# A change to a kernel

A Trainium2 kernel in raw Bass. Each change is traced through the code before it is run; then its result is given, and at the end why.

## The inputs

From the reference program:

~~~python
D_MODEL = 1024
BATCH = 1
SEQ = 256
DEPTH = 2
N_A_LAYERS = DEPTH // 2
N_B_LAYERS = DEPTH - N_A_LAYERS
NSA_HEADS = 16
NSA_KV_HEADS = 4
NSA_GROUP = NSA_HEADS // NSA_KV_HEADS
HEAD_DIM = 64
CMP_BLOCK = 32
CMP_STRIDE = 16
SEL_BLOCK = 64
SEL_TOP_N = 16
WINDOW = 512
PHI_HIDDEN = 256
NSA_Q_W = NSA_HEADS * HEAD_DIM
NSA_KV_W = NSA_KV_HEADS * HEAD_DIM
NSA_IN_W = NSA_Q_W + 6 * NSA_KV_W + 3 * NSA_HEADS
DIFF_HEADS = 8
DIFF_QK_DIM = 64
DIFF_V_DIM = 128
DIFF_Q_W = DIFF_HEADS * 2 * DIFF_QK_DIM
DIFF_V_W = DIFF_HEADS * DIFF_V_DIM
ROT_DIM = HEAD_DIM // 4
ROPE_THETA = 500000.0
FFN_DIM = 2752
CONV_WIDTH = 3
Q_BLOCK = 128
EPS = 1e-6
NEG = -1e30
FORCE = 1e4
kernel_name = "yoco_nsa_diffattn_convglu_trunk"
_drawn_inputs = setup_inputs
def setup_inputs(seed: int = 0) -> dict:
    key = jax.random.key(seed)
    ks = jax.random.split(key, 24)
    f32 = jnp.float32
    def nrm(k, shape, fan):
        return jax.random.normal(k, shape, f32) * (fan ** -0.5)
    def gain(k, shape):
        return 1.0 + 0.02 * jax.random.normal(k, shape, f32)
    NA, NB = N_A_LAYERS, N_B_LAYERS
    return {
        "x": jax.random.normal(ks[0], (BATCH, SEQ, D_MODEL), f32),
        "attn_norm_g": gain(ks[1], (DEPTH, D_MODEL)),
        "ffn_norm_g": gain(ks[2], (DEPTH, D_MODEL)),
        "nsa_w_in": nrm(ks[3], (NA, D_MODEL, NSA_IN_W), D_MODEL),
        "nsa_w_out": nrm(ks[4], (NA, NSA_Q_W, D_MODEL), NSA_Q_W),
        "nsa_phi_pe": 0.1 * jax.random.normal(ks[5], (NA, 2, CMP_BLOCK, HEAD_DIM), f32),
        "nsa_phi_w1": nrm(ks[6], (NA, 2, CMP_BLOCK * HEAD_DIM, PHI_HIDDEN), CMP_BLOCK * HEAD_DIM),
        "nsa_phi_b1": 0.02 * jax.random.normal(ks[7], (NA, 2, PHI_HIDDEN), f32),
        "nsa_phi_w2": nrm(ks[8], (NA, 2, PHI_HIDDEN, HEAD_DIM), PHI_HIDDEN),
        "kv_norm_g": gain(ks[9], (D_MODEL,)),
        "kv_w": nrm(ks[10], (D_MODEL, DIFF_Q_W + DIFF_V_W), D_MODEL),
        "diff_w_q": nrm(ks[11], (NB, D_MODEL, DIFF_Q_W), D_MODEL),
        "diff_lambda": 0.1 * jax.random.normal(ks[12], (NB, 4, DIFF_QK_DIM), f32),
        "diff_subln_g": gain(ks[13], (NB, DIFF_V_DIM)),
        "diff_w_out": nrm(ks[14], (NB, DIFF_V_W, D_MODEL), DIFF_V_W),
        "ffn_w_in": nrm(ks[15], (DEPTH, D_MODEL, 2 * FFN_DIM), D_MODEL),
        "ffn_conv_w": nrm(ks[16], (DEPTH, CONV_WIDTH, 2 * FFN_DIM), CONV_WIDTH),
        "ffn_conv_b": 0.02 * jax.random.normal(ks[17], (DEPTH, 2 * FFN_DIM), f32),
        "ffn_w_out": nrm(ks[18], (DEPTH, FFN_DIM, D_MODEL), FFN_DIM),
        "final_norm_g": gain(ks[19], (D_MODEL,)),
    }
def setup_inputs(seed=0):
    import zlib
    import numpy as np
    out = dict(_drawn_inputs(seed))
    spreads = {}
    factors = {'attn_norm_g': 3.997,
     'nsa_phi_b1': 5.357,
     'kv_norm_g': 4.29,
     'diff_subln_g': 22.225,
     'final_norm_g': 8.031,
     'ffn_norm_g': 2.855,
     'ffn_conv_b': 3.061}
    for name, (base, spread) in spreads.items():
        noise = np.random.default_rng([zlib.crc32(name.encode()), seed]).standard_normal(out[name].shape)
        drawn = base * np.exp(spread * noise) if base else spread * noise
        out[name] = jnp.asarray(drawn.astype(out[name].dtype))
    for name, factor in factors.items():
        out[name] = (out[name] * factor).astype(out[name].dtype)
    return out
~~~

## The kernel

This version passes the check below. Parts that the changes do not touch are left out, as marked.

~~~python
import math
from contextlib import ExitStack
import numpy as np
import concourse.bass as bass
from concourse import mybir
F32 = mybir.dt.float32
F32R = mybir.dt.float32r
BF16 = mybir.dt.bfloat16
I32 = mybir.dt.int32
ALU = mybir.AluOpType
ACT = mybir.ActivationFunctionType
AX = mybir.AxisListType
P = 128
D, S = 1024, 256
TT = S // P
# ... lines 16 to 23 left out
FFN = 2752
NJ = -(-FFN // P)
LAM_INIT = 0.8 - 0.6 * math.exp(-0.3)
LAM_OUT = 1 - LAM_INIT
EPS = 1e-6
# ... lines 29 to 31 left out
GROUPS = [("cmp", 2 * KV_W), ("q", 6 * HD), ("q", 5 * HD), ("q", 5 * HD + 3 * HEADS), ("k", 2 * KV_W), ("v", 2 * KV_W)]
Q_HEAD0 = [0, 0, 6, 11]
Q_HEADS = [0, 6, 5, 5]
NG = len(GROUPS)
# ... lines 36 to 41 left out
C_KV, N_KV = C_F0 + NJ, 8
# ... lines 43 to 45 left out
C_END = C_F1 + NJ
# ... lines 47 to 57 left out
NCOL = O_B1 + 2 * PHI
def width_of(s):
    return 4 * GROUPS[s // 2][1] if s < N_A else W
def stage_of(s):
    return s if s < C_WO else s + N_PHI
def is_ffn(s):
# ... lines 64 to 72 stand in the diff
hid_pre hid_z hid_z2 hid_w hid_y hid_t hid_ready hidT_bank hidT_ready kcmp_bank kcmp_ready vcmp_bank vcmp_ready
cmp_scores cmp_masked cmp_max cmp_shift cmp_exp cmp_sum cmp_recip cmp_gate cmp_valid cmp_p cmpT_bank cmpT_ready
scores smax negmax probs recip factor scaled_p pT_bank pT_act pT_dve oT_bank oT_act oT_hi oT_lo
x_new u_bank conv0 gate1 val1 gate2 val2 silu prod a_hi a_lo
dk_bank dk_act dk_dve dq_bank dq_done dv_done
# ... lines 78 to 85 stand in the diff
        sem = {n: ctx.enter_context(nc.semaphore(n)) for n in SEMS}
        stage_full = [sem["stage0_full"], sem["stage1_full"]]
        stage_out_full = [sem["stage_out0_full"], sem["stage_out1_full"]]
        x = sb("x", [P, TT, D])
        cols = sb("cols", [P, NCOL])
        ident = sb("ident", [P, P])
        identb = sb("identb", [P, P], BF16)
# ... lines 93 to 97 left out
        wout_hi = sb("wout_hi", [P, 2, D], F32R)
        wout_lo = sb("wout_lo", [P, 2, D], F32R)
# ... lines 100 to 113 left out
        stat = sb("stat", [P, 660])
# ... lines 115 to 142 left out
        vcmp = tokB_flat.rearrange("p (h d) -> p h d", h=HEADS)
        xs = tokB_flat.rearrange("p (t c) -> p t c", t=TT)
        o_tok = tokB_flat.rearrange("p (t h d) -> p t h d", t=TT, h=DH)
        final_g = tokA_flat[:, 0:D]
        vals_nsa = vals[:, :, :].rearrange("p t (y g u d) -> p t y g u d", y=2, g=KVH, u=2)
# ... lines 148 to 153 stand in the diff
        den = stat[:, 136:200].rearrange("p (u c) -> p u c", c=4)
        rec = stat[:, 200:264].rearrange("p (u c) -> p u c", c=4)
        fac = stat[:, 264:328].rearrange("p (u c) -> p u c", c=4)
        cmx = stat[:, 328:360].rearrange("p (t h) -> p t h", t=TT)
        csum = stat[:, 360:392].rearrange("p (t h) -> p t h", t=TT)
        crec = stat[:, 392:424].rearrange("p (t h) -> p t h", t=TT)
        cfac = stat[:, 424:456].rearrange("p (t h) -> p t h", t=TT)
        gz = stat[:, 456:552].rearrange("p (t c) -> p t c", t=TT)
        lam2 = stat[:, 552:554]
        lame = stat[:, 554:556]
        neg_lam = stat[:, 556:557]
        sq_sub = stat[:, 560:576]
        ms_sub = stat[:, 576:592]
        rstd_sub = stat[:, 592:608]
        newton_sub = stat[:, 628:644]
# ... lines 169 to 178 left out
        def _(sp):
            for t in range(TT):
                sp.dma_start(x[:, t, :], a_x[t]).then_inc(sem["x_in"], 16)
            sp.dma_start(ident[:, :], a_ident).then_inc(sem["ident_in"], 16)
            sp.dma_start(cols[:, 0:O_PE], a_cols[:, 0:O_PE]).then_inc(sem["gains_in"], 16)
            def load(n, dst, src, prev_s, prev_phi):
                if prev_s is not None:
                    sp.wait_ge(sem["in_lo"], prev_s + 1)
                if prev_phi is not None:
                    sp.wait_ge(sem["phi_used"], prev_phi + 1)
                sp.dma_start(dst, src).then_inc(stage_full[n % 2], 16)
            def load_main(s, src, width):
                n = stage_of(s)
                prev_phi = n - 2 - N_A if C_WO <= s < C_WO + 2 else None
                prev_s = s - 2 if s >= 2 and prev_phi is None else None
                load(n, stage[:, n % 2, 0:width], src, prev_s, prev_phi)
            for s in range(N_A):
                w4 = width_of(s)
# ... lines 197 to 203 stand in the diff
            for i in range(N_WO):
                load_main(C_WO + i, a_wo[i], W)
            ffn_in = a_ffn_in.rearrange("l j p c -> (l j) p c")
            ffn_out = a_ffn_out.rearrange("l j p c -> (l j) p c")
            def load_ffn(layer, first):
                f0 = layer * NJ
                for j in range(2):
                    load_main(first + j, a_ffn_in[layer, j], W)
                    if layer:
                        sp.wait_ge(sem["conv_params"], f0 + j - 1)
                    sp.dma_start(stage_out[:, j, :], a_ffn_out[layer, j]).then_inc(stage_out_full[j], 16)
                with sp.Fori(f0, f0 + NJ - 3, 2) as n:
                    for b in range(2):
                        sp.wait_ge(sem["in_lo"], n + (first - f0 + b + 1))
                        sp.dma_start(stage[:, b, :], ffn_in[2 + b:][n]).then_inc(stage_full[b], 16)
                        sp.wait_ge(sem["conv_params"], n + (b + 1))
                        sp.dma_start(stage_out[:, b, :], ffn_out[2 + b:][n]).then_inc(stage_out_full[b], 16)
            load_ffn(0, C_F0)
            for i in range(N_KV):
                load_main(C_KV + i, a_kv[i], W)
            for i in range(N_DQ):
                load_main(C_DQ + i, a_dq[i], W)
            for i in range(N_DO):
                load_main(C_DO + i, a_do[i], W)
            sp.wait_ge(sem["dk_bank"], 4)
# ... lines 229 to 235 stand in the diff
        def _(pe_):
            mm = pe_.matmul
            cmask2 = cmask[:, :].unsqueeze(1).to_broadcast([P, 2, P])
            def three(out, xh, xl, wh, wl, start, stop):
                mm(out, xh, wh, start=start, stop=False)
# ... lines 241 to 245 left out
            def xT(inst, src, waits):
                for b in range(4):
                    waits(b)
                    for kk in range(2):
                        for t in range(TT):
                            k = 2 * b + kk
                            last = pe_.transpose(free_banks[b][:, (kk * TT + t) * P:(kk * TT + t + 1) * P],
                                                 src[:, t, k * P:(k + 1) * P], ident[:, :])
                    last.then_inc(sem["xT_bank"], 1)
            def project(s0, h_hi, h_lo, out, width, k_tiles, h_waits=None, between=None):
                for half in range(2):
# ... lines 257 to 260 left out
                    for k in range(k_tiles):
                        kk = half * k_tiles + k
                        if h_waits is not None:
                            pe_.wait_ge(sem["xT_hi"], h_waits + kk + 1)
                            pe_.wait_ge(sem["xT_lo"], h_waits + kk + 1)
# ... lines 266 to 268 left out
                    last.then_inc(sem["in_used"], 1)
                    if half == 0 and between is not None:
                        between()
            def out_project(s0, h_hi, h_lo, h_waits, per_chunk, between=None):
                for c in range(4):
# ... lines 274 to 277 left out
                    for t in range(TT):
# ... lines 279 to 284 left out
                        if c == 3 and t == 0:
                            last.then_inc(sem["y0_ready"], 1)
                    last.then_inc(sem["in_used"], 1)
                    if between is not None:
                        between(c)
            def ffn(layer, first):
                f0 = layer * NJ
                def up(j, b, h_waits=None):
# ... lines 293 to 295 left out
                    for g in range(2):
                        for k in range(KT):
                            if h_waits is not None and g == 0:
                                pe_.wait_ge(sem["xT_hi"], h_waits + max(k + 1, 2))
                                pe_.wait_ge(sem["xT_lo"], h_waits + max(k + 1, 2))
# ... lines 301 to 307 left out
                    last.then_inc(sem["in_used"], 1)
                def down(j, b, start, stop):
                    pe_.wait_ge(sem["a_lo"], j + (f0 + 1))
                    pe_.wait_ge(sem["out_lo"], j + (f0 + 1))
                    for t in range(TT):
# ... lines 313 to 315 left out
                        if stop and t == 0:
                            last.then_inc(sem["y0_ready"], 1)
                    last.then_inc(sem["out_used"], 1)
# ... lines 319 to 328 left out
            pe_.wait_ge(sem["ident_in"], 16)
# ... lines 330 to 344 left out
            def wait_x(b):
                if b == 0:
                    pe_.wait_ge(sem["x_in"], 16 * TT)
            xT(0, x, wait_x)
            for g, (kind, width) in enumerate(GROUPS):
# ... lines 350 to 354 left out
                if g == 1:
                    pe_.wait_ge(sem["proj_act"], 1)
                    perm = ident[:, :].rearrange("p (u r) -> p r u", r=2)
# ... lines 358 to 368 left out
            for pr in range(2):
                pe_.wait_ge(sem["qT_act"], 4)
                pe_.wait_ge(sem["qT_dve"], 4)
                for y in range(2):
                    for t in range(TT):
                        last = pe_.transpose(psT[:, pr, (y * TT + t) * P:(y * TT + t + 1) * P],
                                             k_tok[:, t, 4 * y + 2 * pr:4 * y + 2 * pr + 2, :].rearrange("p h d -> p (h d)"), ident[:, :])
# ... lines 376 to 382 stand in the diff
                g, t, m2 = UNITS[u]
                m, nk = 2 * g + m2, (t + 1) * P
                if u < 2:
                    pe_.wait_ge(sem["proj_act"], NG - 1 + u)
                    pe_.wait_ge(sem["proj_dve"], NG - 1 + u)
# ... lines 388 to 390 left out
                for e in range(2):
# ... lines 392 to 394 left out
                    last = mm(bank[:, :, t * P:nk], identb[:, :], cmask2, start=False, stop=True)
# ... lines 396 to 433 left out
            for v in range(2):
                for half in range(2):
# ... lines 436 to 441 left out
                    last.then_inc(sem["phi_used"], 1)
# ... lines 443 to 487 left out
            def wait_scaled(n):
                def f(b):
                    pe_.wait_ge(sem["scaled_dve" if b < 2 else "scaled_act"], TT * n)
                return f
            xT(1, xs, wait_scaled(1))
            ffn(0, C_F0)
            def wait_x1(b):
                if b == 0:
                    pe_.wait_ge(sem["x_new"], 2 * TT)
# ... lines 497 to 507 left out
            for g in range(6):
                if g >= 2:
                    pe_.wait_ge(sem["proj_act"], NG + g - 1)
                    pe_.wait_ge(sem["proj_dve"], NG + g - 1)
# ... lines 512 to 514 left out
                if g == 3:
                    pe_.wait_ge(sem["rope_done"], 4 + 2)
                    pe_.wait_ge(sem["xT_hi"], 4 * KT)
                    pe_.wait_ge(sem["xT_lo"], 4 * KT)
# ... lines 519 to 526 left out
            pe_.wait_ge(sem["proj_act"], NG + 6)
            pe_.wait_ge(sem["proj_dve"], NG + 6)
# ... lines 529 to 582 left out
            xT(3, xs, wait_scaled(2))
            ffn(1, C_F1)
        @block.gpsimd
        def _(pool):
            for s in (C_WO, C_WO + 1):
                n = stage_of(s)
                pool.wait_ge(stage_full[n % 2], 16 * (n // 2 + 1))
                pool.wait_ge(sem["in_used"], s - 1)
# ... lines 591 to 599 left out
        def _(act):
            def split(s, halves=(0, 1)):
                n, w = stage_of(s), width_of(s)
                act.wait_ge(stage_full[n % 2], 16 * (n // 2 + 1))
                if s >= 2:
                    act.wait_ge(sem["in_used"], s - 1)
                for h in halves:
                    cs = slice(h * w // 2, (h + 1) * w // 2)
                    act.activation(win_hi[:, s % 2, cs], stage[:, n % 2, cs], ACT.Copy).then_inc(sem["in_hi"], 1)
            def h_hi(dst, off, inst, lo_done=0, ks=range(KT)):
                for k in ks:
                    if k % 2 == 0:
                        act.wait_ge(sem["xT_bank"], 4 * inst + k // 2 + 1)
                        if lo_done:
# ... lines 614 to 625 stand in the diff
            def x_in(t):
                act.wait_ge(sem["x_in"], 16 * TT)
            def x_new(n):
                def f(t):
                    act.wait_ge(sem["x_new"], TT * n + t + 1)
                return f
            def ffn(layer, first, normalise):
                f0 = layer * NJ
                def split_in(j, b, h):
                    slot = (first + b) % 2
                    if h == 0:
                        act.wait_ge(stage_full[slot], 8 * j + (16 * (stage_of(first + b) // 2 + 1) - 8 * b))
                        act.wait_ge(sem["in_used"], j + (first - 1))
                    act.activation(win_hi[:, slot, h * W // 2:(h + 1) * W // 2], stage[:, slot, h * W // 2:(h + 1) * W // 2],
                                   ACT.Copy).then_inc(sem["in_hi"], 1)
                def split_out(j, b, wait=True):
                    act.wait_ge(stage_out_full[b], 8 * j + (8 * f0 + 16 - 8 * b))
                    if wait:
                        act.wait_ge(sem["out_used"], j + (f0 - 1))
                    act.activation(wout_hi[:, b, :], stage_out[:, b, 0:D], ACT.Copy).then_inc(sem["out_hi"], 1)
                def step(j, b, split_next=True, split_wout=True, late=False):
# ... lines 647 to 649 left out
                    for g in range(2):
                        if g == 1:
                            act.wait_ge(sem["in_used"], j + (first + 1))
                        act.activation(conv[:, b, g, :], (psT, psO)[g][:, b, 0:S], ACT.Identity,
                                       bias=prm[:, b, 4 * g + 3:4 * g + 4], scale=prm[:, b, 4 * g + 2:4 * g + 3]).then_inc(sem["conv0"], 1)
# ... lines 655 to 661 left out
                    if not (isinstance(j, int) and j + f0 < 2):
                        act.wait_ge(sem["out_used"], j + (f0 - 1))
                    act.activation(act_hi[:, b, :], prod[:, b, :], ACT.Copy).then_inc(sem["a_hi"], 1)
# ... lines 665 to 675 left out
                split_in(1, 1, 1)
                step(0, 0)
                step(1, 1)
                with act.Fori(0, NJ // 2 - 2) as i:
                    for b in range(2):
# ... lines 681 to 686 stand in the diff
            h_hi(hA_hi, O_AG, 0, ks=range(4, KT))
            split(1)
            norm(0, x_in)
            for c in range(N_A):
                if c % 2 and c < N_A - 1:
                    g = c // 2
                    kind, width = GROUPS[g]
                    if g == 0:
                        act.wait_ge(sem["rstd"], 1)
                    act.wait_ge(sem["in_used"], c + 1)
                    for t in range(TT):
                        bank = psA[:, 2 * (g % 2) + t, :]
                        r = rstd[:, t:t + 1]
                        if kind == "cmp":
                            last = act.activation(kvc[:, t, :], bank, ACT.Copy, scale=r)
                        if kind == "q":
                            nh, h0 = Q_HEADS[g], Q_HEAD0[g]
                            if g == 3:
                                act.activation(gz[:, t, :], bank[:, nh * HD:width], ACT.Copy, scale=r).then_inc(sem["gate_z"], 1)
                            last = act.activation(tokA[:, t, h0:h0 + nh, :], bank[:, 0:nh * HD].rearrange("p (h d) -> p h d", d=HD),
                                                  ACT.Copy, scale=r)
                        if kind == "k":
                            last = act.activation(k_tok[:, t, :, :], bank.rearrange("p (h d) -> p h d", d=HD), ACT.Copy, scale=r)
                    last.then_inc(sem["proj_act"], 1)
                    if g == 3:
                        act.wait_ge(sem["gate_z"], 2)
                        act.activation(gz, gz, ACT.Exp, scale=-1.0).then_inc(sem["gate_e"], 1)
                if c + 2 < N_A:
                    split(c + 2)
                if c == 3:
                    for v in range(2):
                        act.wait_ge(sem["pair_T"], v + 1)
                        for r in range(2):
                            act.activation(pairs[r * 64:r * 64 + 64, v, 0:KVH:2, :].rearrange("p h (t u) -> p h t u", t=TT),
                                           psT[0:64, v, :].rearrange("p (h t r u) -> p r h t u", h=2, t=TT, r=2)[:, r],
                                           ACT.Copy).then_inc(sem["pair_act"], 1)
                if c in (9, 10):
                    for i in range(4 * (c - 9), 4 * (c - 9) + 4, 2):
                        act.wait_ge(sem["qT_bank"], i + 1)
                        act.activation(qT[:, i:i + 2, :].rearrange("p m q -> p (m q)"), free_banks[i % 4], ACT.Copy).then_inc(sem["qT_act"], 1)
            act.wait_ge(sem["zero"], 3)
            for pr in range(2):
                act.wait_ge(sem["kT_bank"], pr + 1)
                for e in range(2):
                    act.activation(keysT[e * 64:e * 64 + 64, e, 2 * pr * 512:(2 * pr + 1) * 512], psT[0:64, pr, :],
                                   ACT.Copy).then_inc(sem["kT_act"], 1)
            act.wait_ge(sem["in_used"], N_A)
            act.activation(vals_nsa[:, 1, :, :, :, :].rearrange("p y g u d -> p (y g) u d"),
                           psA[:, 3, :].rearrange("p (h d) -> p h d", d=HD).unsqueeze(2).to_broadcast([P, 8, 2, HD]),
                           ACT.Copy, scale=rstd[:, 1:2]).then_inc(sem["proj_act"], 1)
# ... lines 737 to 749 left out
            def nsa_rest(u):
# ... lines 751 to 755 left out
                act.activation(pT[:, (u // 2) % 2, 0:2 * nb, 2 * m2, :], psT[:, 0, 0:2 * nb * P].rearrange("p (i q) -> p i q", q=P),
                               ACT.Copy).then_inc(sem["pT_act"], 1)
            def oT_hi(w):
                g, t = w // TT, w % TT
                act.wait_ge(sem["oT_bank"], w + 1)
                for e in range(2):
                    act.activation(hB_hi[e * 64:e * 64 + 64, 2 * g:2 * g + 2, t * P:(t + 1) * P],
                                   psO[e * 64:e * 64 + 64, w % 2, :].rearrange("p (m e q) -> p e m q", m=2, e=2)[:, e],
                                   ACT.Copy).then_inc(sem["oT_hi"], 1)
# ... lines 765 to 768 left out
            act.activation(hid_b, hid_a, ACT.Tanh, scale=math.sqrt(2 / math.pi)).then_inc(sem["hid_t"], 1)
# ... lines 770 to 772 left out
            act.activation(hidT.rearrange("p t c -> p (t c)"), psO[:, 1, 0:128], ACT.Copy, scale=0.5).then_inc(sem["hidT_ready"], 1)
            act.activation(hidTv.rearrange("p t g r c -> p (t g) r c"),
                           psO[:, 1, 128:256].rearrange("p (x c) -> p x c", c=CP).unsqueeze(2).to_broadcast([P, 2 * KVH, 8, CP]),
                           ACT.Copy, scale=0.5).then_inc(sem["hidT_ready"], 1)
            act.wait_ge(sem["kcmp_bank"], 1)
            for e in range(2):
                act.activation(kcT[e * 64:e * 64 + 64, e, :, :].rearrange("p g c -> p (g c)"), psO[e * 64:e * 64 + 64, 0, 0:64],
                               ACT.Copy).then_inc(sem["kcmp_ready"], 1)
            exps(3, 1, "", free_nsa)
            act.wait_ge(sem["cmp_shift"], 1)
            act.activation(cmp_p, cmp_s, ACT.Exp, scale=SCALE).then_inc(sem["cmp_exp"], 1)
            for u in range(2, NU):
                nsa_rest(u)
                if u == 3:
                    act.wait_ge(sem["cmpT_bank"], 1)
                    act.activation(cmp_pT.rearrange("p t b q -> p (t b q)"), psO[:, 1, :], ACT.Copy).then_inc(sem["cmpT_ready"], 1)
# ... lines 789 to 800 left out
            act.wait_ge(sem["rstd"], 3)
            for c in range(12):
                g = c // 2
                if c % 2:
                    act.wait_ge(sem["in_used"], C_KV + c + 1)
# ... lines 806 to 815 left out
                if c == 7:
                    for i in range(4):
                        act.wait_ge(sem["dk_bank"], i + 1)
                        act.activation(keysT[0:64, 0, i * 512:(i + 1) * 512], free_banks[i][0:64, :], ACT.Copy).then_inc(sem["dk_act"], 1)
# ... lines 820 to 822 left out
            for i in range(0, 4):
                act.wait_ge(sem["dq_bank"], i + 1)
                act.activation(qrT[:, 2 * i:2 * i + 2, :].rearrange("p m q -> p (m q)"), free_banks[i], ACT.Copy).then_inc(sem["dq_done"], 1)
# ... lines 826 to 844 left out
            head_squares(ND - 1)
            for b in range(4):
                if b == 3:
                    split(C_DO + 2)
                act.wait_ge(sem["oT2_bank"], b + 1)
                act.activation(hB_hi[:, 2 * b:2 * b + 2, :].rearrange("p m q -> p (m q)"), free_banks[b], ACT.Copy,
# ... lines 851 to 857 stand in the diff
            def split(s, halves=(0, 1)):
                n, w = stage_of(s), width_of(s)
                for h in halves:
                    cs = slice(h * w // 2, (h + 1) * w // 2)
                    dve.wait_ge(sem["in_hi"], 2 * s + h + 1)
                    last = dve.tensor_tensor(win_lo[:, s % 2, cs], stage[:, n % 2, cs], win_hi[:, s % 2, cs].bitcast(F32), sub)
                if 1 in halves:
                    last.then_inc(sem["in_lo"], 1)
            n_hi = [0]
            n_newton = [0]
            n_y = [0]
            def h_lo(dst, src_hi, off, inst, ks=range(KT)):
                for k in ks:
                    n_hi[0] += 1
# ... lines 872 to 881 stand in the diff
                    dve.scalar_tensor_tensor(t, out, -0.5, out, ALU.mult, ALU.mult).then_inc(sem["newton"], 1)
                    newton_done()
                    dve.tensor_tensor(t, t, m, ALU.mult).then_inc(sem["newton"], 1)
                    newton_done()
                    dve.scalar_tensor_tensor(out, t, 1.5, out, ALU.add, ALU.mult).then_inc(sem["newton" if it < 2 else out_sem], 1)
# ... lines 887 to 893 stand in the diff
            def rope(src, dst, nh):
                n_rope[0] += 1
                half = ROT // 2
                t1, t2 = rope_t[:, 0, :, 0:nh, :], rope_t[:, 1, :, 0:nh, :]
                c = cosv.unsqueeze(2).to_broadcast([P, TT, nh, ROT])
                dve.tensor_tensor(t1, src[:, :, :, 0:ROT], c, ALU.mult).then_inc(sem["rope_t1"], 1)
                for a in range(2):
                    sn = sinv[:, :, a * half:(a + 1) * half].unsqueeze(2).to_broadcast([P, TT, nh, half])
                    dve.tensor_tensor(t2[:, :, :, a * half:(a + 1) * half], src[:, :, :, (1 - a) * half:(2 - a) * half], sn,
                                      ALU.mult).then_inc(sem["rope_t2"], 1)
                dve.wait_ge(sem["rope_t1"], n_rope[0])
# ... lines 905 to 911 stand in the diff
                        dve.wait_ge(sem["y0_ready"], n_y[0])
# ... lines 913 to 921 stand in the diff
                f0 = layer * NJ
                def split_in(j, b, h):
                    slot = (first + b) % 2
                    dve.wait_ge(sem["in_hi"], 2 * j + (2 * first + h + 1))
                    cs = slice(h * W // 2, (h + 1) * W // 2)
# ... lines 927 to 929 left out
                def split_out(j, b):
                    dve.wait_ge(sem["out_hi"], j + (f0 + 1))
                    dve.tensor_tensor(wout_lo[:, b, :], stage_out[:, b, 0:D], wout_hi[:, b, :].bitcast(F32), sub).then_inc(sem["out_lo"], 1)
                    dve.tensor_copy(prm[:, b, :], stage_out[:, b, D:OW]).then_inc(sem["conv_params"], 1)
                def tap(j, b, g, k, wait, done):
                    wait()
                    dve.scalar_tensor_tensor(conv[:, b, g, k:S], (psT, psO)[g][:, b, 0:S - k], prm[:, b, 4 * g + 2 - k:4 * g + 3 - k],
                                             conv[:, b, g, k:S], ALU.mult, ALU.add).then_inc(sem[done], 1)
                def step(j, b, split_next=True, split_wout=True):
# ... lines 939 to 946 left out
                    dve.tensor_tensor(prod[:, b, :], silu[:, b, :], conv[:, b, 1, :], ALU.mult).then_inc(sem["prod"], 1)
# ... lines 948 to 960 left out
                with dve.Fori(0, NJ // 2 - 1) as i:
                    for b in range(2):
                        step(2 * i + b, b)
                step(NJ - 2, 0, layer == 0)
                step(NJ - 1, 1, False, False)
            dve.memset(keysT[64:128, 0, :], 0.0).then_inc(sem["zero"], 1)
            dve.memset(keysT[0:64, 1, :], 0.0).then_inc(sem["zero"], 1)
            dve.wait_ge(sem["gains_in"], 16)
# ... lines 969 to 978 stand in the diff
                if c % 2 and kind != "v":
                    dve.wait_ge(sem["in_used"], c + 1)
                    if kind == "q":
                        nh, h0 = Q_HEADS[g], Q_HEAD0[g]
                        dve.wait_ge(sem["proj_act"], g + 1)
# ... lines 984 to 993 left out
                if c + 2 < N_A:
                    split(c + 2)
# ... lines 996 to 1010 left out
                if c == 7:
                    dve.wait_ge(sem["gate_e"], 1)
                    dve.tensor_scalar(gz, gz, 1.0, None, ALU.add).then_inc(sem["gate_e1"], 1)
                    dve.wait_ge(sem["gate_e1"], 1)
                    dve.reciprocal(gates[:, :, :, :].rearrange("p t h c -> p t (h c)"), gz).then_inc(sem["gates_ready"], 1)
# ... lines 1016 to 1024 left out
            dve.wait_ge(sem["in_used"], N_A)
            dve.tensor_scalar(vals_nsa[:, 0, :, :, :, :].rearrange("p y g u d -> p (y g) u d"),
                              psA[:, 2, :].rearrange("p (h d) -> p h d", d=HD).unsqueeze(2).to_broadcast([P, 8, 2, HD]),
                              rstd[:, 0:1], None, ALU.mult).then_inc(sem["proj_dve"], 1)
            lam_in = cols[:, O_LAM:O_COS].rearrange("p (a b d) -> p a b d", a=2, b=2)
            dve.tensor_tensor(rope_t[:, 0, :, 0:4, :].rearrange("p a h r -> p a (h r)"), lam_in[:, :, 0, :], lam_in[:, :, 1, :], ALU.mult).then_inc(sem["lam_prod"], 1)
            dve.wait_ge(sem["lam_prod"], 1)
            dve.tensor_reduce(lam2, rope_t[:, 0, :, 0:4, :].rearrange("p a h r -> p a (h r)"), AX.X, ALU.add).then_inc(sem["lam_sum"], 2)
            def maxima(u, t, pre):
# ... lines 1034 to 1038 left out
                dve.tensor_scalar(nmx[:, u, :], mx[:, u, :], -SCALE, None, ALU.mult).then_inc(sem[pre + "negmax"], 1)
            def reciprocals(u, pre):
                dve.wait_ge(sem[pre + "probs"], 4 * (u + 1))
                dve.reciprocal(rec[:, u, :], den[:, u, :]).then_inc(sem[pre + "recip"], 1)
# ... lines 1043 to 1053 left out
            def scale_probs(u):
# ... lines 1055 to 1057 left out
                dve.tensor_tensor(fac[:, u, :].rearrange("p (e y) -> p e y", e=2), rec[:, u, :].rearrange("p (e y) -> p e y", e=2),
                                  gates[:, t, h0:h0 + 2, 1:3], ALU.mult).then_inc(sem["factor"], 1)
                dve.wait_ge(sem["factor"], u + 1)
                for e in range(2):
                    for y in range(2):
                        pr_ = probs[:, u % 2, e, y, 0:(t + 1) * P]
                        dve.tensor_scalar(pr_, pr_, fac[:, u, 2 * e + y:2 * e + y + 1], None, ALU.mult).then_inc(sem["scaled_p"], 1)
# ... lines 1065 to 1074 left out
            dve.wait_ge(sem["phi_used"], N_PHI)
            dve.tensor_tensor(hid, psO[0:64, 0, :].rearrange("p (v f) -> p v f", v=2), b1, ALU.add).then_inc(sem["hid_z"], 1)
            copy_pT(0)
            dve.wait_ge(sem["hid_z"], 1)
            dve.tensor_tensor(hid_a, hid, hid, ALU.mult).then_inc(sem["hid_z2"], 1)
            dve.wait_ge(sem["hid_z2"], 1)
            dve.tensor_scalar(hid_b, hid_a, 0.044715, 1.0, ALU.mult, ALU.add).then_inc(sem["hid_w"], 1)
            dve.wait_ge(sem["hid_w"], 1)
            dve.tensor_tensor(hid_a, hid_b, hid, ALU.mult).then_inc(sem["hid_y"], 1)
            maxima(2, 1, "")
            dve.wait_ge(sem["hid_t"], 1)
            dve.scalar_tensor_tensor(hid, hid_b, 1.0, hid, ALU.add, ALU.mult).then_inc(sem["hid_ready"], 1)
            copy_pT(1)
            maxima(3, 1, "")
            for t in range(TT):
                dve.wait_ge(sem["cmp_scores"], t + 1)
                mk = cols[:, O_CM + t * CP:O_CM + (t + 1) * CP].unsqueeze(1).unsqueeze(1).to_broadcast([P, 2, 2, CP])
                for mq in range(2):
                    for a in range(2):
# ... lines 1094 to 1096 left out
                        dve.tensor_tensor(dst, src, mk, ALU.add).then_inc(sem["cmp_masked"], 1)
# ... lines 1098 to 1103 left out
            for b in range(2):
                dve.tensor_tensor(vcmp[:, 8 * b:8 * b + 8, :].rearrange("p (g j) d -> p g j d", g=2),
                                  psO[:, 1, 2 * b * P:(2 * b + 2) * P].rearrange("p (g d) -> p g d", g=2).unsqueeze(2).to_broadcast([P, 2, 4, P]),
                                  rowmask.rearrange("p (g j) -> p g j", g=2).unsqueeze(3).to_broadcast([P, 2, 4, P]),
                                  ALU.mult).then_inc(sem["vcmp_ready"], 1)
            scale_probs(2)
            def compressed_probs():
                dve.wait_ge(sem["cmp_exp"], 1)
                dve.tensor_reduce(csum, cmp_p, AX.X, ALU.add).then_inc(sem["cmp_sum"], 1)
                dve.wait_ge(sem["cmp_sum"], 1)
                dve.reciprocal(crec, csum).then_inc(sem["cmp_recip"], 1)
                dve.wait_ge(sem["cmp_recip"], 1)
                dve.tensor_tensor(cfac, crec, gates[:, :, :, 0], ALU.mult).then_inc(sem["cmp_gate"], 1)
                dve.wait_ge(sem["cmp_gate"], 1)
                dve.tensor_tensor(cfac, cfac, cols[:, O_CV:O_CV + TT].unsqueeze(2).to_broadcast([P, TT, HEADS]), ALU.mult).then_inc(sem["cmp_valid"], 1)
                dve.wait_ge(sem["cmp_valid"], 1)
                dve.tensor_tensor(cmp_p, cmp_p, cfac.unsqueeze(3).to_broadcast(bc), ALU.mult).then_inc(sem["cmp_p"], 1)
# ... lines 1121 to 1144 left out
            for c in range(12):
                g = c // 2
                if c % 2:
                    dve.wait_ge(sem["in_used"], C_KV + c + 1)
                    if g in (0, 1, 4, 5):
                        dst = tokA if g < 2 else tokB
                        dve.wait_ge(sem["proj_act"], NG + g + 1)
# ... lines 1152 to 1154 left out
                    else:
                        dve.tensor_scalar(vals[:, 0, (g - 2) * 512:(g - 1) * 512], psA[:, 2 * (g % 2), :], rstd[:, 0:1], None, ALU.mult).then_inc(sem["proj_dve"], 1)
# ... lines 1157 to 1164 left out
            dve.tensor_scalar(neg_lam, neg_lam, -LAM_INIT, None, ALU.add).then_inc(sem["lam_ready"], 1)
            dve.wait_ge(sem["lam_ready"], 1)
            ND = DH // 2 * TT
            def mix_probs(u):
# ... lines 1169 to 1172 left out
                dve.scalar_tensor_tensor(fac[:, u, 0:2], d2[:, :, 0], neg_lam, r2[:, :, 1], ALU.mult, ALU.mult).then_inc(sem["dfactor"], 1)
                dve.wait_ge(sem["dfactor"], u + 1)
                for e in range(2):
                    p0 = probs[:, u % 2, e, 0, 0:nk]
                    dve.scalar_tensor_tensor(p0, probs[:, u % 2, e, 1, 0:nk], fac[:, u, e:e + 1], p0, ALU.mult, ALU.add).then_inc(sem["dmixed"], 1)
            def out_heads(u):
                hp, t = u // TT, u % TT
                dve.wait_ge(sem["do_bank"], u + 1)
                for e in range(2):
                    dve.tensor_scalar(o_tok[:, t, 2 * hp + e, :], psO[:, u % 2, e * DV:(e + 1) * DV], rec[:, u, 2 * e:2 * e + 1],
                                      None, ALU.mult).then_inc(sem["do_ready"], 1)
            r_sub = rstd_sub.rearrange("p (t h) -> p t h", t=TT)
            def heads_rstd(half):
# ... lines 1186 to 1188 left out
                dve.tensor_scalar(part(ms_sub), part(sq_sub), 1.0 / (DV * LAM_OUT ** 2), EPS / LAM_OUT ** 2, ALU.mult, ALU.add).then_inc(sem["sub_ms"], 1)
# ... lines 1190 to 1192 left out
            def scale_heads(b):
                hs = slice(2 * b, 2 * b + 2)
                dve.tensor_tensor(o_tok[:, :, hs, :], o_tok[:, :, hs, :], r_sub[:, :, hs].unsqueeze(3).to_broadcast([P, TT, 2, DV]),
                                  ALU.mult).then_inc(sem["sub_scaled"], 1)
            def heads_lo(b):
                dve.wait_ge(sem["oT_hi"], 2 * KVH * TT + b + 1)
                dve.scalar_tensor_tensor(hB_lo[:, 2 * b:2 * b + 2, :].rearrange("p m q -> p (m q)"), free_banks[b], gain(O_SG, 0),
                                         hB_hi[:, 2 * b:2 * b + 2, :].rearrange("p m q -> p (m q)").bitcast(F32), ALU.mult, sub).then_inc(sem["oT_lo"], 1)
# ... lines 1201 to 1220 left out
            heads_lo(1)
            heads_rstd(1)
            scale_heads(2)
            scale_heads(3)
            heads_lo(2)
            split(C_DO + 2)
# ... lines 1227 to 1237 stand in the diff
        k, n = w.shape
        return np.ascontiguousarray(w.reshape(k // P // per, per, P, n).transpose(0, 2, 1, 3).reshape(-1, P, per * n))
    def col(v):
        return v.reshape(-1, P).T
    win = i["nsa_w_in"][0]
    q, kv, gt = win[:, :HEADS * HD], win[:, HEADS * HD:HEADS * HD + 6 * KV_W], win[:, HEADS * HD + 6 * KV_W:]
    kc, vc, ks, vs, kw, vw = (kv[:, n * KV_W:(n + 1) * KV_W] for n in range(6))
    groups = [np.concatenate([kc, vc], 1), q[:, :6 * HD], q[:, 6 * HD:11 * HD], np.concatenate([q[:, 11 * HD:], gt], 1),
              np.concatenate([ks, kw], 1), np.concatenate([vs, vw], 1)]
    arrays = {f"w_group{n}": ktiles(g, 4) for n, g in enumerate(groups)}
    arrays["x_tiles"] = i["x"].reshape(TT, P, D)
    arrays["w_phi"] = ktiles(i["nsa_phi_w1"][0].reshape(2 * CMP_BLOCK * HD, PHI), 8)
    arrays["w_nsa_out"] = ktiles(i["nsa_w_out"][0], 2)
    def column_groups(w):
        return np.concatenate([ktiles(w[:, n:n + 512], 4) for n in range(0, w.shape[1], 512)], 0)
    arrays["w_kv"] = column_groups(i["kv_w"])
    arrays["w_dq"] = column_groups(i["diff_w_q"][0])
    arrays["w_dout"] = ktiles(i["diff_w_out"][0], 2)
    pad = NJ * P - FFN
    fin = np.pad(i["ffn_w_in"].reshape(2, D, 2, FFN), ((0, 0), (0, 0), (0, 0), (0, pad)))
    fin = fin.reshape(2, KT, P, 2, NJ, P).transpose(0, 4, 2, 1, 3, 5).reshape(2, NJ, P, W)
    fout = np.pad(i["ffn_w_out"], ((0, 0), (0, pad), (0, 0))).reshape(2, NJ, P, D)
# ... lines 1260 to 1267 left out
    rowmask = ((rows[:, None] // CP == np.arange(8)[None, :]) & (rows[:, None] % CP < NCMP)).astype(f)
    lam = np.broadcast_to(i["diff_lambda"][0].reshape(1, -1), (P, 4 * HD))
    inv = np.float32(500000.0) ** (-np.arange(ROT // 2, dtype=f) / f(ROT // 2))
    ang = np.arange(S, dtype=f)[:, None] * inv[None, :]
    cos, sin = np.cos(ang).astype(f), np.sin(ang).astype(f)
    def tok(v):
        return v.reshape(TT, P, -1).transpose(1, 0, 2).reshape(P, -1)
    pos = np.arange(S)
    visible = (np.arange(CP)[None, :] * CMP_STRIDE + CMP_BLOCK - 1 <= pos[:, None]) & (np.arange(CP)[None, :] < NCMP)
    cmp_mask = np.where(visible, 0.0, NEG).astype(f)
    cmp_any = visible.any(1, keepdims=True).astype(f)
    b1 = np.broadcast_to(i["nsa_phi_b1"][0].reshape(1, -1), (P, 2 * PHI))
    table = [col(i["attn_norm_g"][0]), col(i["attn_norm_g"][1]), col(i["ffn_norm_g"][0]), col(i["ffn_norm_g"][1]), col(i["kv_norm_g"]),
             i["diff_subln_g"][0][:, None], pe, w2, rowmask, lam, tok(np.concatenate([cos, cos], 1)), tok(np.concatenate([-sin, sin], 1)),
             tok(cmp_mask), tok(cmp_any), b1]
    arrays["param_cols"] = np.ascontiguousarray(np.concatenate(table, 1).astype(f))
    assert arrays["param_cols"].shape == (P, NCOL)
    arrays["ident"] = np.eye(P, dtype=f)
    arrays["final_g"] = np.ascontiguousarray(np.broadcast_to(i["final_norm_g"][None, :], (P, D)))
    return arrays
def kernel(**inputs):
    import ml_dtypes
# ... lines 1290 to 1302 stand in the diff
~~~

## The check

Each version is built for the chip and then run in the instruction-level simulator with its race detector on. The run must end, and the outputs must be finite and agree with the reference within bounds. A version can fail by a data race, a semaphore race, a deadlock, NaN or inf, wrong values, a read of memory that it has not written, or a refusal by the build. The simulator fills memory that was never written with NaN and refuses most reads of bytes that still belong to an earlier tile. The race detector takes semaphore waits and drains, with what follows from them, as order. Queue order serves between TensorE's matmuls and transposes, except in the row-tile case below; on another engine it does not order a compute instruction's write after an earlier compute instruction's read, whatever the distance. It also counts as data races, when nothing orders them, two engines on one PSUM bank and 32-partition quadrant, reads included; two matmuls from different row tiles of one tiling mode into one bank and quadrant; and two Pool instructions in which different Q7 cores both read or both write the same 16 partitions, the cores being counted from each operand's start partition. A wait on an engine's compute instruction covers its earlier compute instructions. Most reads of SBUF or PSUM bytes last written under another tensor's name are refused, padding included.

## Change 1, to the kernel above

~~~diff
--- before.py
+++ after.py
@@ -64,9 +64,9 @@
     return C_F0 <= s < C_KV or C_F1 <= s < C_END
 def ffn_before(s):
     return max(0, min(s - C_F0, NJ)) + max(0, min(s - C_F1, NJ))
-SEMS = """x_in gains_in params_in ident_in mask_in identb_in final_in stage0_full stage1_full stage_out0_full stage_out1_full phi_used
+SEMS = """x_in gains_in params_in ident_in mask_in identb_ready final_in stage0_full stage1_full stage_out0_full stage_out1_full phi_used
 in_hi in_lo in_used out_hi out_lo out_used conv_params
-newton xT_bank xT_hi xT_lo square mean_sq root rstd scaled_dve scaled_act y0_ready
+newton xT_bank xT_hi xT_lo square mean_sq mean_sq_t root rstd scaled_dve scaled_act y0_ready
 proj proj_act proj_dve rope_ready rope_t1 rope_t2 rope_done gate_z gate_e gate_e1 gates_ready
 pair_T pair_act pair_dve blocks_ready zero
 qT_bank qT_act qT_dve kT_bank kT_act kT_dve
@@ -78,8 +78,8 @@
 lam_prod lam_sum lam_exp lam_diff lam_ready
 dscores dsmax dnegmax dprobs drecip dfactor dscaled dmixed dT_bank dT_ready do_bank do_sq do_ready
 sub_ms sub_root sub_rstd sub_scaled oT2_bank
-out_scaled out_ready stored""".split()
-def build(nc, a_x, a_cols, a_ident, a_identb, a_mask, a_groups, a_phi, a_wo, a_ffn_in, a_ffn_out, a_kv, a_dq, a_do, a_final, a_out):
+x_gain out0_ready out1_ready stored""".split()
+def build(nc, a_x, a_cols, a_ident, a_mask, a_groups, a_phi, a_wo, a_ffn_in, a_ffn_out, a_kv, a_dq, a_do, a_final, a_out):
     with ExitStack() as ctx:
         def sb(name, shape, dt=F32):
             return ctx.enter_context(nc.sbuf_tensor(name, shape, dt))
@@ -148,6 +148,7 @@
         ssq = stat[:, 0:TT]
         ms = stat[:, 2:2 + TT]
         rstd = stat[:, 4:4 + TT]
+        root = stat[:, 6:6 + TT]
         newton = stat[:, 610:610 + TT]
         mx = stat[:, 8:72].rearrange("p (u c) -> p u c", c=4)
         nmx = stat[:, 72:136].rearrange("p (u c) -> p u c", c=4)
@@ -197,7 +198,6 @@
                 load_main(s, a_groups[s // 2][s % 2], w4)
                 if s == 1:
                     sp.dma_start(cols[:, O_PE:NCOL], a_cols[:, O_PE:NCOL]).then_inc(sem["params_in"], 16)
-                    sp.dma_start(identb[:, :], a_identb).then_inc(sem["identb_in"], 16)
                     sp.dma_start(cmask[:, :], a_mask).then_inc(sem["mask_in"], 16)
             for i in range(N_PHI):
                 load(N_A + i, stage[:, i % 2, 0:W], a_phi[i], N_A - 2 + i if i < 2 else None, i - 2 if i >= 2 else None)
@@ -229,7 +229,7 @@
             sp.dma_start(final_g, a_final).then_inc(sem["final_in"], 16)
             load_ffn(1, C_F1)
             for t in range(TT):
-                sp.wait_ge(sem["out_ready"], t + 1)
+                sp.wait_ge(sem[("out0_ready", "out1_ready")[t]], 1)
                 sp.dma_start(a_out[t], x[:, t, :]).then_inc(sem["stored"], 16)
             sp.wait_ge(sem["stored"], 16 * TT)
         @block.tensor
@@ -376,7 +376,7 @@
                 last.then_inc(sem["kT_bank"], 1)
             pe_.wait_ge(sem["kT_act"], 4)
             pe_.wait_ge(sem["kT_dve"], 4)
-            pe_.wait_ge(sem["identb_in"], 16)
+            pe_.wait_ge(sem["identb_ready"], 1)
             pe_.wait_ge(sem["mask_in"], 16)
             UNITS = [(g, t, m2) for g in range(KVH) for t in range(TT) for m2 in range(2)]
             def nsa_scores(u):
@@ -614,12 +614,15 @@
                             act.wait_ge(sem["xT_lo"], lo_done + k + 2)
                     act.activation(dst[:, k, :], free_banks[k // 2][:, (k % 2) * S:(k % 2 + 1) * S], ACT.Copy,
                                    scale=gain(off, k)).then_inc(sem["xT_hi"], 1)
-            def norm(n, wait_x):
+            def norm(n, wait_x, roots=None):
                 for t in range(TT):
                     wait_x(t)
                     act.activation(squares[:, t, :], x[:, t, :], ACT.Square, accum_out=ssq[:, t:t + 1]).then_inc(sem["square"], 1)
+                    if roots is not None:
+                        act.wait_ge(sem["mean_sq_t"], TT * roots + t + 1)
+                        act.activation(root[:, t:t + 1], ms[:, t:t + 1], ACT.Sqrt).then_inc(sem["root"], 1)
             def normalise(n, wait_x):
-                norm(n, wait_x)
+                norm(n, wait_x, n // 2)
                 act.wait_ge(sem["rstd"], n + 1)
                 for t in range(TT):
                     act.activation(xs[:, t, D // 2:D], x[:, t, D // 2:D], ACT.Copy, scale=rstd[:, t:t + 1]).then_inc(sem["scaled_act"], 1)
@@ -681,6 +684,8 @@
                         step(2 * i + (2 + b), b)
                 step(NJ - 2, 0, layer == 0)
                 step(NJ - 1, 1, layer == 0, False, layer == 0)
+            act.wait_ge(sem["ident_in"], 16)
+            act.activation(identb[:, :], ident[:, :], ACT.Copy).then_inc(sem["identb_ready"], 1)
             act.wait_ge(sem["gains_in"], 16)
             h_hi(hA_hi, O_AG, 0, ks=range(4))
             split(0)
@@ -851,7 +856,10 @@
                                scale=gain(O_SG, 0)).then_inc(sem["oT_hi"], 1)
             split(C_DO + 3)
             ffn(1, C_F1, lambda: normalise(3, x_new(2)))
-            norm(4, x_new(3))
+            norm(4, x_new(3), 2)
+            act.wait_ge(sem["x_gain"], 1)
+            act.wait_ge(sem["rstd"], 5)
+            act.activation(x[:, 0, :], xs[:, 0, :], ACT.Copy, scale=rstd[:, 0:1]).then_inc(sem["out0_ready"], 1)
         @block.vector
         def _(dve):
             sub = ALU.subtract
@@ -872,10 +880,10 @@
                     dve.wait_ge(sem["xT_hi"], n_hi[0] + n_hi[0] % 2)
                     dve.scalar_tensor_tensor(dst[:, k, :], free_banks[k // 2][:, (k % 2) * S:(k % 2 + 1) * S], gain(off, k),
                                              src_hi[:, k, :].bitcast(F32), ALU.mult, sub).then_inc(sem["xT_lo"], 1)
+            def newton_done():
+                n_newton[0] += 1
+                dve.wait_ge(sem["newton"], n_newton[0])
             def rsqrt(m, t, out, out_sem):
-                def newton_done():
-                    n_newton[0] += 1
-                    dve.wait_ge(sem["newton"], n_newton[0])
                 dve.tensor_scalar(out.bitcast(I32), m.bitcast(I32), -0.5, float(0x5F3759DF), ALU.mult, ALU.add).then_inc(sem["newton"], 1)
                 for it in range(3):
                     newton_done()
@@ -887,7 +895,7 @@
             def norm(n):
                 dve.wait_ge(sem["square"], TT * (n + 1))
                 dve.tensor_scalar(ms, ssq, 1.0 / D, EPS, ALU.mult, ALU.add).then_inc(sem["mean_sq"], 1)
-                dve.wait_ge(sem["mean_sq"], n + 1)
+                dve.wait_ge(sem["mean_sq"], n // 2 + 1)
                 rsqrt(ms, newton, rstd, "rstd")
                 dve.wait_ge(sem["rstd"], n + 1)
             n_rope = [0]
@@ -905,7 +913,7 @@
                 dve.wait_ge(sem["rope_t2"], 2 * n_rope[0])
                 dve.tensor_tensor(dst[:, :, :, 0:ROT], t1, t2, ALU.add).then_inc(sem["rope_done"], 1)
                 dve.wait_ge(sem["rope_done"], n_rope[0])
-            def add_y(done, count):
+            def add_y(done, count, after=None):
                 n_y[0] += 1
                 for t in range(TT):
                     if t == 0:
@@ -913,9 +921,26 @@
                     else:
                         dve.wait_ge(sem[done], count)
                     dve.tensor_tensor(x[:, t, :], psA[:, 2 * t:2 * t + 2, :].rearrange("p n c -> p (n c)"), x[:, t, :], ALU.add).then_inc(sem["x_new"], 1)
+                    if after is not None:
+                        after(t)
+            def mean_square(n, roots):
+                def f(t):
+                    dve.wait_ge(sem["square"], TT * n + t + 1)
+                    dve.tensor_scalar(ms[:, t:t + 1], ssq[:, t:t + 1], 1.0 / D, EPS, ALU.mult, ALU.add).then_inc(sem["mean_sq_t"], 1)
+                return f
+            def rstd_of_root(n, roots):
+                dve.wait_ge(sem["root"], TT * (roots + 1))
+                dve.reciprocal(rstd, root).then_inc(sem["newton"], 1)
+                newton_done()
+                dve.scalar_tensor_tensor(newton, rstd, -0.5, rstd, ALU.mult, ALU.mult).then_inc(sem["newton"], 1)
+                newton_done()
+                dve.tensor_tensor(newton, newton, ms, ALU.mult).then_inc(sem["newton"], 1)
+                newton_done()
+                dve.scalar_tensor_tensor(rstd, newton, 1.5, rstd, ALU.add, ALU.mult).then_inc(sem["rstd"], 1)
+                dve.wait_ge(sem["rstd"], n + 1)
             def normalise(n, chunks):
-                add_y("in_used", chunks)
-                norm(n)
+                add_y("in_used", chunks, mean_square(n, n // 2))
+                rstd_of_root(n, n // 2)
                 for t in range(TT):
                     dve.tensor_scalar(xs[:, t, 0:D // 2], x[:, t, 0:D // 2], rstd[:, t:t + 1], None, ALU.mult).then_inc(sem["scaled_dve"], 1)
             def ffn(layer, first, normalise):
@@ -969,10 +994,10 @@
             h_lo(hA_lo, hA_hi, O_AG, 0, range(4))
             split(0)
             h_lo(hA_lo, hA_hi, O_AG, 0, range(4, KT))
+            split(1)
             norm(0)
             dve.memset(kcT, 0.0).then_inc(sem["zero"], 1)
             dve.memset(blocks[:, :, :, :, NCMP:CP], 0.0).then_inc(sem["zero"], 1)
-            split(1)
             for c in range(N_A):
                 g = c // 2
                 kind, width = GROUPS[g]
@@ -1227,11 +1252,19 @@
             heads_lo(3)
             split(C_DO + 3)
             ffn(1, C_F1, lambda: normalise(3, C_DO + N_DO))
-            add_y("out_used", 2 * NJ)
-            norm(4)
             dve.wait_ge(sem["final_in"], 16)
-            for t in range(TT):
-                dve.scalar_tensor_tensor(x[:, t, :], x[:, t, :], rstd[:, t:t + 1], final_g, ALU.mult, ALU.mult).then_inc(sem["out_ready"], 1)
+            final_mean = mean_square(4, 2)
+            def times_gain(t):
+                if t == 0:
+                    final_mean(t)
+                dve.wait_ge(sem["x_new"], 3 * TT + t + 1)
+                dve.tensor_tensor(xs[:, t, :], x[:, t, :], final_g, ALU.mult).then_inc(sem["x_gain"], 1)
+                if t == 1:
+                    final_mean(t)
+            add_y("out_used", 2 * NJ, times_gain)
+            rstd_of_root(4, 2)
+            dve.wait_ge(sem["x_gain"], 2)
+            dve.tensor_scalar(x[:, 1, :], xs[:, 1, :], rstd[:, 1:2], None, ALU.mult).then_inc(sem["out1_ready"], 1)
 def _layout(i):
     f = np.float32
     def ktiles(w, per):
@@ -1290,13 +1323,12 @@
     import concourse.bacc as bacc
     from concourse.bass_utils import run_bass_kernel_spmd
     arrays = _layout({k: np.asarray(v) for k, v in inputs.items()})
-    arrays["identb"] = np.eye(P).astype(ml_dtypes.bfloat16)
     arrays["causal"] = np.where(np.arange(P)[None, :] <= np.arange(P)[:, None], 0.0, NEG).astype(ml_dtypes.bfloat16)
     nc = bacc.Bacc("TRN2", target_bir_lowering=False, num_devices=1)
     arrays = {f"in_{n}": a for n, a in arrays.items()}
     ap = {n[3:]: nc.dram_tensor(n, a.shape, mybir.dt.from_np(a.dtype), kind="ExternalInput").ap() for n, a in arrays.items()}
     out = nc.dram_tensor("out", (TT, P, D), F32, kind="ExternalOutput").ap()
-    build(nc, ap["x_tiles"], ap["param_cols"], ap["ident"], ap["identb"], ap["causal"], [ap[f"w_group{g}"] for g in range(NG)],
+    build(nc, ap["x_tiles"], ap["param_cols"], ap["ident"], ap["causal"], [ap[f"w_group{g}"] for g in range(NG)],
           ap["w_phi"], ap["w_nsa_out"], ap["w_ffn_in"], ap["w_ffn_out"], ap["w_kv"], ap["w_dq"], ap["w_dout"], ap["final_g"], out)
     r = run_bass_kernel_spmd(nc, [arrays], core_ids=[0])
     return r.results[0]["out"].reshape(1, S, D)
~~~

### Trace

1. Hunks in order.
 - SEMS: `identb_in` becomes `identb_ready`. `mean_sq_t`, `x_gain`, `out0_ready`, `out1_ready` are added. `out_scaled`, `out_ready` go. `a_identb` leaves `build`.
 - `root = stat[:, 6:8]` is new.
 - SP: the identb DMA is dropped, and the stores wait on `out0_ready`/`out1_ready`.
 - PE: waits `identb_ready` ≥ 1.
 - ACT: `norm` gains `roots` (Sqrt per t, inc `root`). It builds `identb` from `ident`. A tail writes x[:,0].
 - DVE: `newton_done` is hoisted and the `mean_sq` wait is `n // 2 + 1`. `add_y` takes `after`. `mean_square` and `rstd_of_root` are new, `normalise` uses them, `split(1)` moves before `norm(0)`, and the tail is new.
 - Host: the identb array and argument are dropped.

2. Signature against call. `build(nc, a_x, a_cols, a_ident, a_mask, a_groups, ...)` meets `ap["x_tiles"], ap["param_cols"], ap["ident"], ap["causal"], [...]`: same order, same count. `ml_dtypes` is still used for causal. Semaphores change by −3 +5 = +2; the printed names total about 137, under the 256 the Trainium skill's overview gives.

3. identb. Does anyone read it before it is written? ACT waits `ident_in` ≥ 16, copies 128×128 to bf16 (0 and 1 exact), inc `identb_ready`. PE waits ≥ 1 exactly where it waited for `identb_in`, ahead of the first printed use, `mm(bank[:, :, t * P:nk], identb[:, :], ...)`. The ident DMA is SP's third and waits for nothing. Both engines only read ident. Closed by the PE wait.

4. DVE `split(1)` moved up. It waits `in_hi` ≥ 2·1+1+1 = 4. ACT issues h_hi(0..3), split(0), h_hi(4..7), split(1), then norm(0); split(1) there needs only `stage_full[1]` ≥ 16, as s < 2. So in_hi reaches 4 before ACT could depend on rstd. No cycle. The `zero` order (keysT twice, kcT third, blocks fourth) is kept, so `zero` ≥ 3 still covers kcT.

5. `mean_sq` counts. DVE `norm` runs for n = 0 (wait 1), and then only n = 2 can remain (wait 2), since normalise(1), normalise(3) and the final one now take the other path. The call for n = 2 is on lines left out; `act.wait_ge(sem["rstd"], 3)` before the kv columns agrees with it. rstd then goes 1, 2, 3, 4, 5, matching each `n + 1`.

6. `mean_sq_t` and `root` counts. n=1: roots 0, DVE increments to 1, 2; ACT waits 1, 2; root reaches 2; DVE waits TT·1 = 2. n=3: 3, 4 and root 4. n=4 with roots 2: waits 5, 6 and root 6. Squares total 2 per n, so DVE waits 3,4 / 7,8 / 9,10. These agree.

7. Is there a deadlock in the interleave? First trip t=0: DVE adds, `x_new` = 2n-dependent value (1, 5 or 7); ACT waits that, squares; DVE waits the square, writes ms[0]; ACT takes the root, then waits x_new for t=1. DVE waits `in_used` or `out_used` from PE, adds, x_new rises. PE's last chunk needs only splits already queued on both engines (`split(C_DO + 3)` stands before ffn(1)); the last down projection needs a_lo and out_lo already issued. No cycle.

8. Races on the small columns. ssq[t]: ACT at n=4 overwrites what DVE read at n=3; ACT passed the `mean_sq_t` wait of n=3. At n=3 the earlier read was in norm(2), and ACT waited rstd ≥ 3. ms[t]: DVE overwrites after ACT's Sqrt read, ordered by DVE's root wait, and after its own read in `tensor_tensor(newton, newton, ms)`, ordered by `newton_done`. root[t]: ACT rewrites after DVE's reciprocal, ordered by ACT's rstd wait. The ms read in `rstd_of_root` follows its write through mean_sq_t → ACT → root. Columns 6:8 lie between rstd (4:6) and mx (8:72).

9. rstd overwritten by `dve.reciprocal(rstd, root)`. Earlier ACT readers precede the Square whose count DVE waited. DVE's own earlier reads (a write after a read on DVE is not queue-ordered) at n=3 incremented `scaled_dve`, on which PE waits before xT(3), then PE → ACT → DVE. For n=1 the same runs through projections and PE. ACT reads the result after `rstd` ≥ n+1.

10. Newton arithmetic. r = 1/sqrt(m); newton = −0.5·r²·m; r·(1.5 + newton). That is the correct step, refining the Sqrt table's error. Increments 3, `newton_done` 3; rsqrt has 1+6+2 = 9 increments and 9 waits, so the running total stays aligned. Reciprocal is on VectorE, Sqrt on ScalarE, both legal.

11. Tail, t=0. `final_mean(0)` waits square ≥ 9. Then x_new ≥ 3·2+0+1 = 7, then xs[0] = x[0]·final_g, x_gain 1. `final_in` ≥ 16 now precedes `add_y`; SP issues final_g before `load_ffn(1, C_F1)`, so no cycle. xs (tokB) was last read by PE's xT(3), and DVE's h_lo waits on xT_hi, which follow xT_bank. final_g is in tokA, disjoint.

12. Tail, t=1. x_new ≥ 8, xs[1] written, x_gain 2, then ms[1] after square ≥ 10. Could ACT's Square output `squares[:, 1, :]` overlap xs[1], which is written before that square wait? And could the FFN's act_hi/act_lo lie in tokB, since at t=0 PE still runs the t=1 half? Those definitions are left out; nothing printed shows the overlap. Unresolved, and not counted as a fault.

13. Output writes. ACT's x[0] write: DVE's read of x[0] is covered by `x_gain` ≥ 1, whose first increment is the t=0 one on the same in-order engine. ACT's own Square read of x[0] is an earlier read on a non-TensorE queue, but square → DVE → rstd 5 → ACT wait orders it. DVE's x[1] write: ACT's Square of t=1 is covered by root ≥ 6, DVE's own read by `x_gain` ≥ 2, rstd by the wait at the end of `rstd_of_root`. SP stores each half after its own semaphore.

14. Value: (x·g)·rstd equals the former product up to rounding.

15. Weighing. Every printed count and dependency closes. The riskiest new access is ACT's write of x[:, 0, :] after its own Square read, closed by `act.wait_ge(sem["rstd"], 5)`; the residual doubt is unseen aliasing of xs in step 12. The forecast is a pass.

Verdict before the run: it passes the check (chance of passing: 86 in 100).

### Result

The version passed the check.

## Why change 1 passed

A near version failed with a data race:

~~~text
RaceCondition: Single-core race (core 0)
READ(x) without proper synchronization with prior op WRITE(x) which is DVE instruction #955, but this READ is only synchronized with DVE instructions through #952.
Prior Instruction I-4562 : DVE TensorTensor wait:S[out_used]>=44 out=[dt.float32@x_set+1024:[[2048, 128], [1, 1024]]] in=[dt.float32@psA_set+1024:[[2048, 128], [1, 1024]], dt.float32@x_set+1024:[[2048, 128], [1, 1024]]] op=AluOpType.add  update:S[x_new]++1
[cut]
~~~

From that version to this one:

~~~diff
--- before.py
+++ after.py
@@ -1258,4 +1258,5 @@
                 if t == 0:
                     final_mean(t)
+                dve.wait_ge(sem["x_new"], 3 * TT + t + 1)
                 dve.tensor_tensor(xs[:, t, :], x[:, t, :], final_g, ALU.mult).then_inc(sem["x_gain"], 1)
                 if t == 1:
~~~

The place that could most easily break is the final residual add feeding `times_gain`. DVE writes `x[:, t, :]` in `add_y` and the callback reads it at once on the same engine. For t=0, `final_mean(0)` comes first: it waits `square` ≥ 9. ACT's Square of x[0] had itself waited `x_new` ≥ 7, so the add is already covered. For t=1, `final_mean(1)` comes only after the multiply, so nothing earlier covers that add. The line `dve.wait_ge(sem["x_new"], 3 * TT + t + 1)` closes it: 3·2+1+1 = 8, the last increment of four `add_y` calls of two each.

The near version lacks only that line. Its message names the t=1 add: it waits `S[out_used]>=44` (2·22), writes x from element 1024, and is DVE instruction #955, while the read is synchronised through #952 only. The message cuts off the reader; likely it is the t=1 multiply by `final_g`.

The deciding rule is that program order on VectorE does not order a read after a write. The message shows it, and the Trainium skill's VectorE page says the DRAIN does not make a same-engine read-after-write safe. The near version on a chip: not run. The old tail waited `rstd` ≥ 5 in `norm(4)` before its multiply.

The trace in hindsight. The forecast was right. Step 12 holds the decisive fact, `x_new ≥ 8` before xs[1] is written. It records the wait but never asks what its absence would allow, nor contrasts t=1 with t=0, where the square wait already covers the add. Step 15 ranked ACT's write of x[0] as the riskiest access instead. The recounts hold: `x_new` 7 and 8, `square` 9 and 10, `root` 6, nine `newton` increments in `rsqrt` and three in `rstd_of_root`. Step 5's call for n = 2 and step 12's aliasing of xs, `squares` and the FFN buffers rested on left-out lines; the pass settles both for the simulator.

To carry over. When a callback is placed straight after a VectorE write, check for each iteration separately that a semaphore wait that covers that write, or an explicit drain, precedes the read; a wait that covers t=0 may come after the read at t=1.
